# A change to a kernel

A Trainium2 kernel in raw Bass. Each change is traced through the code before it is run; then its result is given, and at the end why.

## The inputs

From the reference program:

~~~python
D_MODEL = 1024
BATCH = 1
SEQ = 256
DEPTH = 2
N_BRANCH = 4
MIX_W = 256
SGU_GROUPS = 4
SGU_CHUNK = 128
N_Q_HEADS = 4
N_KV_HEADS = 2
HEAD_DIM = 64
WINDOW = 128
ROT_DIM = HEAD_DIM // 4
ROPE_THETA = 500000.0
SHORT_CONV = 3
CONFORMER_CONV = 31
N_GROUPS = 4
EXPERTS_PER_GROUP = 4
N_EXPERTS = N_GROUPS * EXPERTS_PER_GROUP
TOP_K = 2
D_EXPERT = 256
EPS = 1e-6
IN_WIDTHS = (MIX_W, MIX_W,
             N_Q_HEADS * HEAD_DIM, N_KV_HEADS * HEAD_DIM, N_KV_HEADS * HEAD_DIM,
             MIX_W, MIX_W, MIX_W,
             MIX_W, MIX_W)
D_IN = sum(IN_WIDTHS)
kernel_name = 'hybrid_gated_branches_hier_moe'
_drawn_inputs = setup_inputs
def setup_inputs(seed: int = 0) -> dict:
    key = jax.random.key(seed)
    ks = jax.random.split(key, 32)
    L = DEPTH
    f32 = jnp.float32
    def nrm(k, shape, scale):
        return jax.random.normal(k, shape, dtype=f32) * scale
    def gain(k, shape):
        return 1.0 + nrm(k, shape, 0.02)
    return {
        'x': nrm(ks[0], (BATCH, SEQ, D_MODEL), 1.0),
        'positions': jnp.broadcast_to(jnp.arange(SEQ, dtype=jnp.int32)[None], (BATCH, SEQ)),
        'norm1_g': gain(ks[1], (L, D_MODEL)),
        'w_in': nrm(ks[2], (L, D_MODEL, D_IN), D_MODEL ** -0.5),
        'sgu_ln_g': gain(ks[3], (L, MIX_W)),
        'sgu_ln_b': nrm(ks[4], (L, MIX_W), 0.02),
        'sgu_w': nrm(ks[5], (L, SGU_GROUPS, SGU_CHUNK, SGU_CHUNK), SGU_CHUNK ** -0.5),
        'sgu_b': gain(ks[6], (L, SGU_GROUPS, SGU_CHUNK)),
        'q_norm_g': gain(ks[7], (L, HEAD_DIM)),
        'k_norm_g': gain(ks[8], (L, HEAD_DIM)),
        'sinks': nrm(ks[9], (L, N_Q_HEADS), 0.5),
        'conv3_w': nrm(ks[10], (L, SHORT_CONV, MIX_W), SHORT_CONV ** -0.5),
        'conv31_w': nrm(ks[11], (L, CONFORMER_CONV, MIX_W), CONFORMER_CONV ** -0.5),
        'conv31_b': nrm(ks[12], (L, MIX_W), 0.02),
        'cnorm_g': gain(ks[13], (L, MIX_W)),
        'cnorm_b': nrm(ks[14], (L, MIX_W), 0.02),
        'w_branch': nrm(ks[15], (L, N_BRANCH, MIX_W, D_MODEL), MIX_W ** -0.5),
        'w_gate': nrm(ks[16], (L, D_MODEL, N_BRANCH * D_MODEL), D_MODEL ** -0.5),
        'b_gate': nrm(ks[17], (L, N_BRANCH * D_MODEL), 0.02),
        'w_o': nrm(ks[18], (L, D_MODEL, D_MODEL), D_MODEL ** -0.5),
        'norm2_g': gain(ks[19], (L, D_MODEL)),
        'w_group': nrm(ks[20], (L, D_MODEL, N_GROUPS), D_MODEL ** -0.5),
        'b_group': nrm(ks[21], (L, N_GROUPS), 0.01),
        'w_expert': nrm(ks[22], (L, D_MODEL, N_EXPERTS), D_MODEL ** -0.5),
        'b_expert': nrm(ks[23], (L, N_EXPERTS), 0.01),
        'w_e_gate': nrm(ks[24], (L, N_EXPERTS, D_MODEL, D_EXPERT), D_MODEL ** -0.5),
        'w_e_up': nrm(ks[25], (L, N_EXPERTS, D_MODEL, D_EXPERT), D_MODEL ** -0.5),
        'w_e_down': nrm(ks[26], (L, N_EXPERTS, D_EXPERT, D_MODEL), D_EXPERT ** -0.5),
    }
def setup_inputs(seed=0):
    import zlib
    import numpy as np
    out = dict(_drawn_inputs(seed))
    spreads = {}
    factors = {'sgu_ln_g': 20.708,
     'sgu_ln_b': 13.836,
     'q_norm_g': 4.017,
     'k_norm_g': 6.623,
     'sinks': 69.518,
     'cnorm_g': 12.097,
     'cnorm_b': 12.986,
     'b_gate': 3.25,
     'b_group': 90.123,
     'b_expert': 20.924,
     'sgu_b': 5.951,
     'norm2_g': 3.518}
    for name, (base, spread) in spreads.items():
        noise = np.random.default_rng([zlib.crc32(name.encode()), seed]).standard_normal(out[name].shape)
        drawn = base * np.exp(spread * noise) if base else spread * noise
        out[name] = __import__('jax').numpy.asarray(drawn.astype(out[name].dtype))
    for name, factor in factors.items():
        out[name] = (out[name] * factor).astype(out[name].dtype)
    return out
~~~

## The kernel

This version passes the check below. Parts that the changes do not touch are left out, as marked.

~~~python
from contextlib import ExitStack
import numpy as np
import concourse.bass as bass
from concourse import mybir
F32 = mybir.dt.float32
F32R = mybir.dt.float32r
I32 = mybir.dt.int32
ALU = mybir.AluOpType
ACT = mybir.ActivationFunctionType
AX = mybir.AxisListType.X
P = 128
EPS = 1e-6
ROPE_THETA = 500000.0
NEG = -1.0e30
RAW = 4
PART = 4
UNIT = 2048
DMAS = 2
def trunk(nc, x_in, positions, norm1_g, w_in, sgu_ln_g, sgu_ln_b, sgu_w, sgu_b, q_norm_g, k_norm_g, sinks,
          conv3_w, conv31_w, conv31_b, cnorm_g, cnorm_b, w_branch, w_gate, b_gate, w_o,
          norm2_g, w_group, b_group, w_expert, b_expert, w_e_gate, w_e_up, w_e_down, out):
    DEPTH, D, D_IN = w_in.shape
    SEQ = x_in.shape[1]
    T = SEQ // P
    KT = D // P
    NBR, MIX = w_branch.shape[1], w_branch.shape[2]
    CT = MIX // P
    GS = sgu_w.shape[1]
    HD = q_norm_g.shape[1]
    NQ = sinks.shape[1]
    NKV = (D_IN - 7 * MIX - NQ * HD) // (2 * HD)
    NH = NQ + NKV
    ROT = HD // 4
    HALF = ROT // 2
    K3, K31 = conv3_w.shape[1], conv31_w.shape[1]
    NG = w_group.shape[2]
    NE = w_expert.shape[2]
    EPG = NE // NG
    F = w_e_gate.shape[3]
    FT = F // P
    NR = NG + NE
# ... lines 42 to 48 left out
    NA, NM = len(units_a), len(units_m)
    assert all(n % r == 0 for n in (NA, NM) for r in (RAW, PART))
    G0, Y0, O0 = 10, 26, 30
    GA = 6
    AHEAD = PART - 1
    def width(n, moe):
        kind, _, h = ("gu", 0, 0) if moe else units_a[n]
        return UNIT // 2 if kind == "in_last" or (kind == "out" and h == 1) else UNIT
    class At:
        def __init__(self, l, passes, moe):
            self.l, self.passes, self.moe = l, passes, moe
        def unit(self, n):
            return (self.l + 1) * NA + self.passes * NM + n if self.moe else self.l * NA + self.passes * NM + n
        def ring(self, n):
            return self.unit(n) + 1
        def slot(self, n, ring):
            return n % ring
        def landed(self, n):
            layers = self.l + 1 if self.moe else self.l
            return 16 * DMAS * (layers * (NA // RAW) + self.passes * (NM // RAW) + n // RAW + 1)
    with ExitStack() as ctx:
        def sb(name, shape, dt=F32):
            return ctx.enter_context(nc.sbuf_tensor(name, shape, dt))
        def sem(name):
            return ctx.enter_context(nc.semaphore(name))
# ... lines 74 to 79 left out
        xn = sb("xn", [P, T, KT, P])
# ... lines 81 to 88 left out
        bx = sb("bx", [P, CT, K3 - 1 + SEQ])
# ... lines 90 to 94 left out
        g2 = sb("g2", [P, KT])
# ... lines 96 to 102 left out
        NROW = K31 + 3 + K3
# ... lines 104 to 121 left out
        mhalf = sb("mhalf", [P, 16])
# ... lines 123 to 125 left out
        ssq = sb("ssq", [P, T])
        rstd = sb("rstd", [P, T])
        v_mu = sb("v_mu", [P, T])
        v_ss = sb("v_ss", [P, T])
        v_rs = sb("v_rs", [P, T])
        qkss = sb("qkss", [P, T * NH])
        qkrs = sb("qkrs", [P, T * NH])
# ... lines 133 to 135 left out
        def take(n):
            at_small[0] += n
            return small[:, at_small[0] - n:at_small[0]]
# ... lines 139 to 142 left out
        cwf = take(NG * 16).rearrange("p (g m) -> p g m", g=NG)
        cwt = take(2 * NG * EPG).rearrange("p (q e) -> p q e", e=EPG)
# ... lines 145 to 148 left out
        tab = sb("tab", [P, 3, 8], I32)
# ... lines 150 to 158 left out
        xg = flat_g[:, 0:4096].rearrange("p (k s) -> p k s", k=KT)
# ... lines 160 to 182 left out
        bank = [ctx.enter_context(nc.psum_tensor(f"bank{i}", [P, 512], F32)) for i in range(8)]
# ... lines 184 to 187 left out
        x_loaded, pos_loaded = sem("x_loaded"), sem("pos_loaded")
        par_g = sem("par_g")
        par_a, par_r = sem("par_a"), sem("par_r")
        consts = sem("consts")
        pool_consts = sem("pool_consts")
        stored = sem("stored")
        dve_step = sem("dve_step")
        names = {}
        def S(name):
            if name not in names:
                names[name] = sem(name)
            return names[name]
        DVE_STEPS = 159
        class Steps:
            def __init__(self, eng, s):
                self.eng, self.s, self.n = eng, s, 0
                self.base = 0
            def at(self, base):
                self.base, self.n = base, 0
            def do(self, ins):
                ins.then_inc(self.s, 1)
                self.n += 1
                self.eng.wait_ge(self.s, self.base + self.n)
            def mark(self, ins):
                ins.then_inc(self.s, 1)
                self.n += 1
                return self.n
            def upto(self, n):
                self.eng.wait_ge(self.s, self.base + n)
        block = ctx.enter_context(nc.Block())
        @block.sync
        def _(sp):
# ... lines 220 to 223 left out
            def norm_gains(l):
                sp.dma_start(g1[:, :], norm1_g[l].rearrange("(p c) -> p c", c=KT)).then_inc(par_g, 16)
            def mixer_parameters(l):
# ... lines 227 to 234 left out
                for w, k in ((conv31_w, K31), (conv31_b, 1), (cnorm_g, 1), (cnorm_b, 1), (conv3_w, K3)):
                    src = w[l] if k > 1 else w[l].unsqueeze(0)
                    sp.dma_start(rows[r:r + k, :], src).then_inc(par_a, 16)
                    r += k
                bgv = b_gate[l].rearrange("(n c) -> n c", c=512)
                sp.dma_start(bg_raw[0:8, :], bgv).then_inc(par_a, 16)
                sp.dma_start(bg_raw[8:16, :], bgv).then_inc(par_a, 16)
            def row(w, l):
                return w[l].unsqueeze(0).to_broadcast([P, w.shape[1]])
            def router_parameters(l):
                sp.dma_start(wr[:, :, 0:NG], w_group[l].rearrange("(p c) e -> p c e", c=KT)).then_inc(par_r, 16)
                sp.dma_start(wr[:, :, NG:NR], w_expert[l].rearrange("(p c) e -> p c e", c=KT)).then_inc(par_r, 16)
                sp.dma_start(rb[0:NG, :], b_group[l].unsqueeze(1)).then_inc(par_r, 16)
                sp.dma_start(rb[NG:NR, :], b_expert[l].unsqueeze(1)).then_inc(par_r, 16)
                sp.dma_start(g2[:, :], norm2_g[l].rearrange("(p c) -> p c", c=KT)).then_inc(par_r, 16)
# ... lines 250 to 286 left out
            def first_units(at, l):
                for n in range(AHEAD):
                    load(at, n, *units_a[n], l)
# ... lines 290 to 314 left out
                sp.wait_ge(S("gp_hi"), before + l + 1)
                router_parameters(nxt)
            for t in range(T):
                sp.wait_ge(S("x_out"), 2 * T * DEPTH + 2 * t + 2)
                sp.dma_start(out[0, P * t:P * t + P, :], x[:, t, :]).then_inc(stored, 16)
            sp.wait_ge(par_a, 16 * 14 * (DEPTH + 1))
            sp.wait_ge(par_g, 16 * (DEPTH + 1))
            sp.wait_ge(par_r, 16 * 5 * (DEPTH + 1))
            sp.wait_ge(stored, 16 * T)
        @block.gpsimd
        def _(pool):
            k = [0]
            def step(ins):
                ins.then_inc(pool_consts, 1)
                k[0] += 1
                pool.wait_ge(pool_consts, k[0])
            g = nc.gpsimd
            step(g.memset(ones[:, :], 1.0))
# ... lines 333 to 364 left out
                                 pattern=[[0, 1]], channel_multiplier=-1))
            step(g.affine_select(out=s12[:, 1:2], in_=s12[:, 1:2], compare_op=ALU.is_ge, fill=1.0, base=7,
                                 pattern=[[0, 1]], channel_multiplier=-1))
            for half in range(2):
                v = bsel_f[0:16, 0:512].rearrange("p (b s) -> p b s", b=4)
                if half:
                    pool.wait_ge(S("bsel_copied"), 1)
                step(g.memset(v, 0.0))
                for off in (0, 8):
                    step(g.affine_select(out=v, in_=v, compare_op=ALU.not_equal, fill=1.0, base=-off - 4 * half,
                                         pattern=[[-1, 4], [0, P]], channel_multiplier=1))
                g.memset(mhalf[:, :], -0.5).then_inc(consts, 1)
            def power(ready, n, dst, src, width, done, l):
                pool.wait_ge(S(ready), l + 1)
                g.tensor_tensor(dst, src, mhalf[:, 0:width], ALU.pow).then_inc(S(done), 1)
            pool.wait_ge(consts, 2)
            with pool.Fori(0, DEPTH) as l:
                power("n1_ms", 0, rstd[:, :], ssq[:, :], T, "n1_rs", l)
                power("v_ms", 0, v_rs[:, :], v_ss[:, :], T, "v_rs_done", l)
                power("qk_ms", 0, qkrs[:, :], qkss[:, :], T * NH, "qk_rs", l)
                power("n2_ms", 0, rstd[:, :], ssq[:, :], T, "n2_rs", l)
            pool.drain()
        @block.scalar
        def _(act):
            a = nc.scalar
            def hi(at, n):
                slot = at.slot(n, RAW)
                act.wait_ge(landed[slot], at.landed(n))
                act.wait_ge(unit_used, at.ring(n))
                w = width(n, at.moe)
                a.activation(w_hi[:, at.slot(n, PART), 0:w], raw[:, slot, 0:w], ACT.Copy).then_inc(hi_done, 1)
            def used(at, n):
                act.wait_ge(unit_used, at.unit(n) + PART + 1)
            def scale_rows(l, n, t):
                act.wait_ge(S(n + "_rs"), l + 1)
                a.activation(xn[:, t, :, :], x[:, t, :].rearrange("q (p c) -> q c p", c=KT), ACT.Identity,
                             scale=rstd[:, t:t + 1]).then_inc(S(n + "_xa"), 1)
            act.wait_ge(S("angles"), 1)
            a.activation(cos_sin[:, :, :, :], rope[:, 0, 0:2, 0:2, :], ACT.Sin).then_inc(S("rope_ready"), 1)
            act.wait_ge(x_loaded, 16 * T)
            for n in range(AHEAD):
                hi(At(0, 0, False), n)
            act.wait_ge(S("tab_zero"), 1)
            with act.Fori(0, DEPTH) as l:
                before = act.value_load(tab[0:1, 0, 7:8], min_val=0, max_val=DEPTH * (NG + 1))
                at = At(l, before, False)
                for t in range(T):
                    act.wait_ge(S("x_out"), 2 * T * l + 2 * t + 2)
                    a.activation(xn[:, t, :, :].rearrange("p k s -> p (k s)"), x[:, t, :], ACT.Square,
                                 accum_out=ssq[:, t:t + 1]).then_inc(S("n1_ssq"), 1)
                scale_rows(l, "n1", 0)
                act.wait_ge(par_g, 16 * (l + 1))
                for k in range(KT):
                    act.wait_ge(S("n1_t"), 4 * l + k // 2 + 1)
# ... lines 419 to 448 left out
                def gate(b):
                    used(at, G0 + 2 * b + 1)
                    for t in range(T):
                        if b == 6 and t == 0:
                            act.wait_ge(S("o_done"), l + 1)
                        a.activation(gates[:, b, t, :], bank[(2 * b + t + 1) % 4][:, :],
                                     ACT.Sigmoid).then_inc(S("gates_done"), 1)
# ... lines 456 to 523 left out
                for t in range(T):
                    act.wait_ge(S("x_mid"), 4 * l + 2 * t + 2)
                    a.activation(xn[:, t, :, :].rearrange("p k s -> p (k s)"), x[:, t, :], ACT.Square,
                                 accum_out=ssq[:, t:t + 1]).then_inc(S("n2_ssq"), 1)
                scale_rows(l, "n2", 0)
                act.wait_ge(par_r, 16 * 5 * (l + 1))
                for k in (0, 1, 4, 5):
                    act.wait_ge(S("n2_t"), 4 * l + k // 2 + 1)
                    a.activation(h32[:, k, :], bank[4 + k // 2][:, 256 * (k % 2):256 * (k % 2) + 256], ACT.Identity,
                                 scale=g2[:, k:k + 1]).then_inc(S("h32_act"), 1)
                for t in range(T):
                    if t == 0:
                        act.wait_ge(S("n2_xa"), l + 1)
                    else:
                        act.wait_ge(S("n2_xd"), l + 1)
                    a.activation(xt_hi[:, t, :, :], xn[:, t, :, :], ACT.Copy).then_inc(S("xt_hi_done"), 1)
                hi(at, 2)
                act.wait_ge(S("gd_done"), l + 1)
                a.activation(r4[:, 2, :, :].rearrange("p t g -> p (t g)"), r4[:, 1, :, :].rearrange("p t g -> p (t g)"),
                             ACT.Exp).then_inc(S("ge_done"), 1)
                for k in range(GA):
                    act.wait_ge(S("g_tp"), KT * l + k + 1)
                    a.activation(xg[:, k, :], bank[4 + k % 4][:, :], ACT.Identity,
                                 scale=g2[:, k:k + 1]).then_inc(S("g_act"), 1)
                    if k == 3:
                        act.wait_ge(S("dm_done"), l + 1)
                        a.activation(r1[:, 8, :], r1[:, 7, :], ACT.Exp).then_inc(S("x2_done"), 1)
                act.wait_ge(S("cmf_done"), l + 1)
                a.activation(cmr[:, :, 0:8], cmf[:, :, :], ACT.Copy).then_inc(S("cm_hi_done"), 1)
                act.wait_ge(S("tab_ready"), l + 1)
                act.wait_ge(S("g_dve"), (KT - GA) * (l + 1))
                act.wait_ge(S("g_act"), GA * (l + 1))
                a.activation(g_hi[:, :, :], xg[:, :, 0:P], ACT.Copy).then_inc(S("gp_hi"), 1)
                npass = act.value_load(tab[0:1, 0, 6:7], min_val=NG, max_val=NG + 1)
                with act.Fori(0, npass) as p:
                    tile = act.value_load(tab[0:1, 1, bass.ds(p + 1, 1)], min_val=0, max_val=NG - 1)
                    PP = before + p
                    at = At(l, PP, True)
                    def silu(e):
                        act.wait_ge(unit_used, at.unit((1, 3, 6, 9)[e]) + PART + 1)
                        a.activation(sil[:, e % 2, :], bank[6 + e % 2][:, 0:F], ACT.Silu).then_inc(S("sil_done"), 1)
                    def hidden(e):
                        act.wait_ge(S("hid_tp"), EPG * PP + e + 1)
                        a.activation(hd_hi[:, e % 2, :, :].rearrange("p f s -> p (f s)"), bank[6 + e % 2][:, 0:F],
                                     ACT.Copy).then_inc(S("hd_hi_done"), 1)
# ... lines 569 to 584 left out
                    silu(3)
                    a.activation(g_hi[:, :, :], xg[:, :, bass.ds(tile * P, P)], ACT.Copy).then_inc(S("gp_hi"), 1)
                    ahead = At(l, PP + 1, True)
                    hi(ahead, 0)
# ... lines 589 to 594 left out
                            used(at, 11)
                        a.activation(z_hi[:, 512 * h:512 * h + 512], bank[4 + h][:, :], ACT.Copy).then_inc(S("z_hi_done"), 1)
                    hi(ahead, 2)
        @block.vector
        def _(dve):
            v = nc.vector
            step = Steps(dve, dve_step)
            def lo(at, n):
                slot, part = at.slot(n, RAW), at.slot(n, PART)
                dve.wait_ge(hi_done, at.unit(n) + 1)
                w = width(n, at.moe)
                v.tensor_tensor(w_lo[:, part, 0:w], raw[:, slot, 0:w], w_hi[:, part, 0:w].bitcast(F32),
                                ALU.subtract).then_inc(split_done, 1)
            def bc(ap, shape, axis):
                return ap.unsqueeze(axis).to_broadcast(shape)
            v.memset(dpad[:, :, 0:K31 - 1], 0.0).then_inc(split_done, RAW)
            v.memset(bx[:, 0, 0:K3 - 1], 0.0).then_inc(unit_used, PART)
            v.memset(bx[:, 1, 0:K3 - 1], 0.0).then_inc(S("x_out"), 2 * T)
            step.do(v.memset(tab_f[:, :, :], 0.0))
            v.tensor_copy(tab[:, :, :], tab_f[:, :, :]).then_inc(S("tab_zero"), 1)
            dve.wait_ge(pos_loaded, 16)
            ang = rope[:, 0, 0:2, 0:2, :]
            cyc = rope[:, 1, 0:2, 0:2, :]
            posf = ssq
            step.do(v.tensor_copy(posf[:, :], posi[:, :]))
            inv = [float(np.float32(ROPE_THETA ** (-2.0 * j / ROT))) for j in range(HALF)]
            for j in range(HALF):
# ... lines 622 to 635 left out
            v.tensor_scalar(ang, ang, pi, -pi, ALU.min, ALU.max).then_inc(S("angles"), 1)
            dve.wait_ge(pool_consts, 14)
            for i in range(3):
                step.do(v.tensor_copy(tab_f[:, i, 0:NG], widx[:, 1, :]))
            n_first = step.n
            def rstd_input(l, n):
                dve.wait_ge(S(n + "_ssq"), T * (l + 1))
                v.tensor_scalar(ssq[:, :], ssq[:, :], 1.0 / D, EPS, ALU.mult, ALU.add).then_inc(S(n + "_ms"), 1)
            def scale_rows(l, n, t):
                dve.wait_ge(S(n + "_rs"), l + 1)
                v.tensor_scalar(xn[:, t, :, :], x[:, t, :].rearrange("q (p c) -> q c p", c=KT), rstd[:, t:t + 1], None,
                                ALU.mult).then_inc(S(n + "_xd"), 1)
            for n in range(AHEAD):
                lo(At(0, 0, False), n)
                if n < 2:
                    dve.wait_ge(pool_consts, 24 + 3 * n)
                    v.tensor_copy(bsel[:, 4 * n:4 * n + 4, :].rearrange("p b s -> p (b s)"),
                                  bsel_f[0:16, 0:512]).then_inc(S("bsel_copied"), 1)
            with dve.Fori(0, DEPTH) as l:
                before = dve.value_load(tab[0:1, 0, 7:8], min_val=0, max_val=DEPTH * (NG + 1))
                step.at(n_first + DVE_STEPS * l)
                at = At(l, before, False)
                rstd_input(l, "n1")
                scale_rows(l, "n1", 1)
                for k in range(KT):
                    dve.wait_ge(S("h_hi_done"), KT * l + 2 * (k // 2) + 2)
                    v.scalar_tensor_tensor(out=h_lo[:, k, :], in0=bank[4 + k // 2][:, 256 * (k % 2):256 * (k % 2) + 256],
# ... lines 663 to 682 left out
                step.do(v.tensor_reduce(v_ss[:, :], v_sq, AX, ALU.add))
                v.tensor_scalar(v_ss[:, :], v_ss[:, :], 1.0 / MIX, EPS, ALU.mult, ALU.add).then_inc(S("v_ms"), 1)
                lo(at, 6)
                dve.wait_ge(S("v_rs_done"), l + 1)
                for t in range(T):
                    step.do(v.scalar_tensor_tensor(out=v_n[:, t, :], in0=v_n[:, t, :], scalar=v_rs[:, t:t + 1],
# ... lines 689 to 695 left out
                v.tensor_scalar(qkss[:, :], qkss[:, :], 1.0 / HD, EPS, ALU.mult, ALU.add).then_inc(S("qk_ms"), 1)
# ... lines 697 to 824 left out
                def conformer_low():
                    dve.wait_ge(S("y_hi_done"), 4 * (l + 1))
                    v.tensor_tensor(y_lo[:, 3, :], d_sig[:, :, :].rearrange("p c s -> p (c s)"),
                                    y_hi[:, 3, :].bitcast(F32), ALU.subtract).then_inc(S("y_lo_done"), 1)
                def merge(n):
                    dve.wait_ge(S("gates_done"), 16 * l + 4 * n + 4)
                    def add(i):
                        t, h = i // 2, i % 2
                        dst = merged[:, t, 512 * h:512 * h + 512]
                        dve.wait_ge(S("y_evac"), 16 * l + 4 * n + i + 1)
                        if n > 1:
                            dve.wait_ge(S("m_add"), 12 * l + 4 * (n - 2) + i + 1)
                        v.tensor_tensor(dst, dst, gates[:, 2 * n + h, t, :], ALU.add).then_inc(S("m_add"), 1)
                    for i in range(4):
                        t, h = i // 2, i % 2
# ... lines 840 to 844 left out
                        dst = merged[:, t, 512 * h:512 * h + 512] if n == 0 else gt
                        v.tensor_tensor(dst, bank[4 * (n % 2) + i][:, :], gt, ALU.mult).then_inc(S("y_evac"), 1)
                        if n == NBR - 1:
                            add(i)
# ... lines 849 to 864 left out
                at_m = At(l, before, True)
                lo(at_m, 0)
                lo(at_m, 1)
                used(NA - 1)
                for i in range(4):
                    xs = x[:, i // 2, 512 * (i % 2):512 * (i % 2) + 512]
                    v.tensor_tensor(xs, bank[4 + i][:, :], xs, ALU.add).then_inc(S("x_mid"), 1)
                at = at_m
                rstd_input(l, "n2")
# ... lines 874 to 884 left out
                dve.wait_ge(S("lt_done"), l + 1)
                v.tensor_scalar(lt[:, :], bank[0][0:NR, 0:SEQ], rb[:, 0:1], None, ALU.add).then_inc(S("lt_sb"), 1)
                dve.wait_ge(S("lg_tp"), l + 1)
                step.do(v.tensor_copy(lg[:, :, :], bank[1][:, 0:T * NR].rearrange("p (t r) -> p t r", t=T)))
# ... lines 889 to 891 left out
                wi = lambda i: bc(widx[:, i, :], [P, T, NG], 1)
                def first_max(dst, val, m, i):
                    step.do(v.tensor_reduce(m, val, AX, ALU.max))
                    step.do(v.tensor_tensor(dst, val, b4(m), ALU.is_equal))
                    step.do(v.tensor_tensor(dst, dst, wi(0), ALU.mult))
                    step.do(v.tensor_reduce(r1[:, i, :], dst, AX, ALU.max))
                    step.do(v.tensor_tensor(dst, dst, b4(r1[:, i, :]), ALU.is_equal))
# ... lines 899 to 955 left out
                step.do(v.tensor_tensor(tab_f[:, 0, 7:8], tab_f[:, 0, 7:8], tab_f[:, 0, 6:7], ALU.add))
                v.tensor_copy(tab[:, :, :], tab_f[:, :, :]).then_inc(S("tab_ready"), 1)
                dve.wait_ge(S("posb_done"), l + 1)
                step.do(v.tensor_copy(posb[:, :], bank[3][:, 0:SEQ]))
                dve.wait_ge(S("cw_done"), l + 1)
                step.do(v.tensor_copy(cwf[:, :, :], bank[0][:, 0:NG * 16].rearrange("p (g n) -> p g n", g=NG)))
                step.do(v.tensor_tensor(cwt[:, :, :].rearrange("p (m g) e -> p g m e", m=2),
                                        cwf[:, :, 0:8].rearrange("p g (m e) -> p g m e", m=2),
                                        cwf[:, :, 8:16].rearrange("p g (m e) -> p g m e", m=2), ALU.add))
                for k in range(GA, KT):
                    if k == KT - 1:
                        dve.wait_ge(S("tab_ready"), l + 1)
                    dve.wait_ge(S("g_tp"), KT * l + k + 1)
                    v.tensor_scalar(xg[:, k, :], bank[4 + k % 4][:, :], g2[:, k:k + 1], None, ALU.mult).then_inc(S("g_dve"), 1)
                assert step.n == DVE_STEPS, ("dve steps of a layer", step.n)
                npass = dve.value_load(tab[0:1, 0, 6:7], min_val=NG, max_val=NG + 1)
                dve.wait_ge(S("gp_hi"), before + l + 1)
                v.tensor_tensor(g_lo[:, :, :], xg[:, :, 0:P], g_hi[:, :, :].bitcast(F32), ALU.subtract).then_inc(S("gp_lo"), 1)
                v.memset(sel_t.bitcast(F32), 0.0).then_inc(S("selt_done"), 1)
                with dve.Fori(0, npass) as p:
                    tile = dve.value_load(tab[0:1, 1, bass.ds(p, 1)], min_val=0, max_val=NG - 1)
                    tile_next = dve.value_load(tab[0:1, 1, bass.ds(p + 1, 1)], min_val=0, max_val=NG - 1)
                    cw = dve.value_load(tab[0:1, 2, bass.ds(p, 1)], min_val=0, max_val=2 * NG - 1)
                    PP = before + p
                    at = At(l, PP, True)
                    cwf2 = cwt.rearrange("p q e -> p (q e)")
                    def hidden(e):
                        dve.wait_ge(S("sil_done"), EPG * PP + e + 1)
                        v.scalar_tensor_tensor(out=hid[:, e % 2, :], in0=sil[:, e % 2, :],
                                               scalar=cwf2[:, bass.ds(cw * EPG + e, 1)], in1=bank[6 + e % 2][:, F:2 * F],
                                               op0=ALU.mult, op1=ALU.mult).then_inc(S("hid_done"), 1)
                    def hidden_lo(e):
                        dve.wait_ge(S("hd_hi_done"), EPG * PP + e + 1)
                        v.tensor_tensor(hd_lo[:, e % 2, :, :].rearrange("p f s -> p (f s)"), bank[6 + e % 2][:, 0:F],
                                        hd_hi[:, e % 2, :, :].rearrange("p f s -> p (f s)").bitcast(F32),
                                        ALU.subtract).then_inc(S("hd_lo_done"), 1)
# ... lines 992 to 1021 left out
                    lo(ahead, 2)
                dve.wait_ge(S("scattered"), before + npass + l + 1)
                for i in range(4):
                    xs = x[:, i // 2, 512 * (i % 2):512 * (i % 2) + 512]
                    v.tensor_tensor(xs, bank[i][:, :], xs, ALU.add).then_inc(S("x_out"), 1)
                dve.wait_ge(S("x_out"), 2 * T * (l + 2))
        @block.tensor
        def _(pe):
            mm = nc.tensor.matmul
            tp = nc.tensor.transpose
            def ready(at, n):
                pe.wait_ge(split_done, at.unit(n) + RAW + 1)
            def three(ps, a2, b2, first, last, shared=False):
                mm(ps, a2[0], b2[0], start=first, stop=False, skip_group_check=shared)
                mm(ps, a2[1], b2[0], start=False, stop=False, skip_group_check=shared)
                return mm(ps, a2[0], b2[1], start=False, stop=last, skip_group_check=shared)
            def parts(at, n, shape, **kw):
                s = at.slot(n, PART)
                return [w[:, s, :].rearrange(shape, **kw) for w in (w_hi, w_lo)]
            def both(pair, *ix):
                return [w[(slice(None),) + ix] for w in pair]
            H = [h_hi, h_lo]
            pe.wait_ge(consts, 2)
            pe.wait_ge(S("tab_zero"), 1)
            with pe.Fori(0, DEPTH) as l:
                before = pe.value_load(tab[0:1, 0, 7:8], min_val=0, max_val=DEPTH * (NG + 1))
# ... lines 1048 to 1063 left out
                last.then_inc(S("cols_tp"), 1)
                def tokens(job, b2, k, t, first, last, col=0, n=512, shared=False):
                    return three(bank[job][:, col:col + n], both(H, k, slice(P * t, P * t + P)), b2, first, last, shared)
                def channels(job, wp, k, kk, f, first, last):
                    fb = f % 2
                    return three(bank[job][:, 256 * fb:256 * fb + 256], both(wp, kk, slice(P * f, P * f + P)),
                                 both(H, k), first and fb == 0, last, True)
# ... lines 1071 to 1135 left out
                def score(ps, h, tq, tk):
                    r = slice(HD * (h // 2), HD * (h // 2) + HD)
                    return mm(ps, qk_t[r, tq, P * (h % 2):P * (h % 2) + P], qk_t[r, tk, 2 * P:3 * P], start=True, stop=True)
# ... lines 1139 to 1196 left out
                Y = [y_hi, y_lo]
# ... lines 1198 to 1225 left out
                for j, (_, k0, tiles) in enumerate(units_a[O0:]):
# ... lines 1227 to 1232 left out
                            t, h = i // 2, i % 2
                            last = three(bank[4 + i][:, :], both(H, k, slice(P * t, P * t + P)),
                                         both(wp, c, slice(512 * h, 512 * h + 512)), k == 0, k == KT - 1)
                    last.then_inc(unit_used, 1)
                pe.wait_ge(S("n2_xa"), l + 1)
                pe.wait_ge(S("n2_xd"), l + 1)
                for k in range(KT):
# ... lines 1240 to 1258 left out
                mm(bank[2][:, 2 * NG:3 * NG], ones[:, :], r4[:, 3, 0, :], start=True, stop=False)
                mm(bank[2][:, 2 * NG:3 * NG], ones[:, :], r4[:, 3, 1, :], start=False, stop=True).then_inc(S("rank_done"), 1)
                pe.wait_ge(S("sel_done"), T * (l + 1))
                pe.wait_ge(S("xt_lo_done"), T * (l + 1))
                for k in range(KT):
                    if k >= 4:
                        pe.wait_ge(S("g_act"), GA * l + k - 4 + 1)
                    for i in range(2 * T):
                        last = mm(bank[4 + k % 4][:, :], (xt_hi, xt_lo)[i % 2][:, i // 2, k, :], sel[:, i // 2, :],
                                  start=i == 0, stop=i == 2 * T - 1)
                    last.then_inc(S("g_tp"), 1)
                    if k == 3:
                        pe.wait_ge(S("diag_done"), T * (l + 1))
# ... lines 1272 to 1276 left out
                        last = mm(bank[0][:, 16 * g:16 * g + 16], sel[:, t, P * g:P * g + P], cmr[:, t, :],
                                  start=t == 0, stop=t == T - 1)
                last.then_inc(S("cw_done"), 1)
                pe.wait_ge(S("g_act"), GA * (l + 1))
                pe.wait_ge(S("g_dve"), (KT - GA) * (l + 1))
                pe.wait_ge(S("tab_ready"), l + 1)
                for i in range(4):
                    mm(bank[i][:, :], bsel[0:4, 4, :], bsel[0:4, 0:4, :].rearrange("p b s -> p (b s)"), start=True, stop=False,
                       skip_group_check=True)
                def scatter():
                    for i in range(4):
                        t, h = i // 2, i % 2
                        for zz in (z_hi, z_lo):
                            last = mm(bank[i][:, :], sel_t[:, P * t:P * t + P], zz[:, 512 * h:512 * h + 512],
                                      start=False, stop=zz is z_lo, skip_group_check=True)
                    last.then_inc(S("scattered"), 1)
                npass = pe.value_load(tab[0:1, 0, 6:7], min_val=NG, max_val=NG + 1)
                with pe.Fori(0, npass) as p:
                    PP = before + p
                    at = At(l, PP, True)
                    pe.wait_ge(S("gp_lo"), PP + l + 1)
                    G = [g_hi, g_lo]
                    HD_ = [hd_hi, hd_lo]
                    def gate_up(e, h, n):
                        ready(at, n)
                        wp = parts(at, n, "p (w c f) -> p w c f", w=2, c=4)
                        for c in range(4):
                            k = 4 * h + c
                            last = three(bank[6 + e % 2][:, :].rearrange("p (w f) -> p w f", w=2), both(G, k),
                                         [w[:, :, c, :] for w in wp], k == 0, k == KT - 1)
                        last.then_inc(unit_used, 1)
                    def hidden_tp(e):
                        pe.wait_ge(S("hid_done"), EPG * PP + e + 1)
                        for f in range(FT):
                            last = tp(bank[6 + e % 2][:, P * f:P * f + P], hid[:, e % 2, P * f:P * f + P], ident[:, :])
                        last.then_inc(S("hid_tp"), 1)
                    def down(e, n):
                        ready(at, n)
                        pe.wait_ge(S("hd_lo_done"), EPG * PP + e + 1)
                        wp = parts(at, n, "p (c m) -> p c m", c=FT)
                        for h in range(2):
                            if e == EPG - 1 and h == 1:
                                last.then_inc(S("y_bank"), 1)
                            for f in range(FT):
                                last = three(bank[4 + h][:, :], both(HD_, e % 2, f), both(wp, f, slice(512 * h, 512 * h + 512)),
                                             e == 0 and f == 0, e == EPG - 1 and f == FT - 1)
                        last.then_inc(unit_used, 1)
# ... lines 1324 to 1343 left out
_INS = ['x', 'positions', 'norm1_g', 'w_in', 'sgu_ln_g', 'sgu_ln_b', 'sgu_w', 'sgu_b', 'q_norm_g', 'k_norm_g', 'sinks',
        'conv3_w', 'conv31_w', 'conv31_b', 'cnorm_g', 'cnorm_b', 'w_branch', 'w_gate', 'b_gate', 'w_o',
        'norm2_g', 'w_group', 'b_group', 'w_expert', 'b_expert', 'w_e_gate', 'w_e_up', 'w_e_down']
def kernel(**inputs):
# ... lines 1348 to 1351 left out
    for name in _INS:
        a = np.ascontiguousarray(inputs[name])
        arrays[f"in_{name}"] = a
        args.append(nc.dram_tensor(f"in_{name}", a.shape, mybir.dt.from_np(a.dtype), kind="ExternalInput").ap())
    args.append(nc.dram_tensor("out_x", inputs["x"].shape, F32, kind="ExternalOutput").ap())
# ... lines 1357 to 1360 left out
~~~

## The check

Each version is built for the chip and then run in the instruction-level simulator with its race detector on. The run must end, and the outputs must be finite and agree with the reference within bounds. A version can fail by a data race, a semaphore race, a deadlock, NaN or inf, wrong values, a read of memory that it has not written, or a refusal by the build. The simulator fills memory that was never written with NaN and refuses most reads of bytes that still belong to an earlier tile.

## Change 1, to the kernel above

~~~diff
--- before.py
+++ after.py
@@ -49,7 +49,6 @@
     NA, NM = len(units_a), len(units_m)
     assert all(n % r == 0 for n in (NA, NM) for r in (RAW, PART))
     G0, Y0, O0 = 10, 26, 30
-    GA = 6
     AHEAD = PART - 1
     def width(n, moe):
         kind, _, h = ("gu", 0, 0) if moe else units_a[n]
@@ -188,7 +187,6 @@
         x_loaded, pos_loaded = sem("x_loaded"), sem("pos_loaded")
         par_g = sem("par_g")
         par_a, par_r = sem("par_a"), sem("par_r")
-        consts = sem("consts")
         pool_consts = sem("pool_consts")
         stored = sem("stored")
         dve_step = sem("dve_step")
@@ -197,7 +195,7 @@
             if name not in names:
                 names[name] = sem(name)
             return names[name]
-        DVE_STEPS = 159
+        DVE_STEPS = 158
         class Steps:
             def __init__(self, eng, s):
                 self.eng, self.s, self.n = eng, s, 0
@@ -315,7 +313,7 @@
                 sp.wait_ge(S("gp_hi"), before + l + 1)
                 router_parameters(nxt)
             for t in range(T):
-                sp.wait_ge(S("x_out"), 2 * T * DEPTH + 2 * t + 2)
+                sp.wait_ge(S("x_out"), 2 * T * (DEPTH - 1) + 2 * t + 2)
                 sp.dma_start(out[0, P * t:P * t + P, :], x[:, t, :]).then_inc(stored, 16)
             sp.wait_ge(par_a, 16 * 14 * (DEPTH + 1))
             sp.wait_ge(par_g, 16 * (DEPTH + 1))
@@ -365,24 +363,24 @@
                                  pattern=[[0, 1]], channel_multiplier=-1))
             step(g.affine_select(out=s12[:, 1:2], in_=s12[:, 1:2], compare_op=ALU.is_ge, fill=1.0, base=7,
                                  pattern=[[0, 1]], channel_multiplier=-1))
+            step(g.memset(mhalf[:, :], -0.5))
+            def power(ready, dst, src, width, done, l):
+                pool.wait_ge(S(ready), l + 1)
+                g.tensor_tensor(dst, src, mhalf[:, 0:width], ALU.pow).then_inc(S(done), 1)
             for half in range(2):
                 v = bsel_f[0:16, 0:512].rearrange("p (b s) -> p b s", b=4)
                 if half:
+                    power("n1_ms", rstd[:, :], ssq[:, :], T, "n1_rs", 0)
                     pool.wait_ge(S("bsel_copied"), 1)
                 step(g.memset(v, 0.0))
                 for off in (0, 8):
                     step(g.affine_select(out=v, in_=v, compare_op=ALU.not_equal, fill=1.0, base=-off - 4 * half,
                                          pattern=[[-1, 4], [0, P]], channel_multiplier=1))
-                g.memset(mhalf[:, :], -0.5).then_inc(consts, 1)
-            def power(ready, n, dst, src, width, done, l):
-                pool.wait_ge(S(ready), l + 1)
-                g.tensor_tensor(dst, src, mhalf[:, 0:width], ALU.pow).then_inc(S(done), 1)
-            pool.wait_ge(consts, 2)
             with pool.Fori(0, DEPTH) as l:
-                power("n1_ms", 0, rstd[:, :], ssq[:, :], T, "n1_rs", l)
-                power("v_ms", 0, v_rs[:, :], v_ss[:, :], T, "v_rs_done", l)
-                power("qk_ms", 0, qkrs[:, :], qkss[:, :], T * NH, "qk_rs", l)
-                power("n2_ms", 0, rstd[:, :], ssq[:, :], T, "n2_rs", l)
+                power("v_ms", v_rs[:, :], v_ss[:, :], T, "v_rs_done", l)
+                power("qk_ms", qkrs[:, :], qkss[:, :], T * NH, "qk_rs", l)
+                power("n2_ms", rstd[:, :], ssq[:, :], T, "n2_rs", l)
+                power("n1_ms", rstd[:, :], ssq[:, :], T, "n1_rs", l + 1)
             pool.drain()
         @block.scalar
         def _(act):
@@ -401,18 +399,20 @@
                              scale=rstd[:, t:t + 1]).then_inc(S(n + "_xa"), 1)
             act.wait_ge(S("angles"), 1)
             a.activation(cos_sin[:, :, :, :], rope[:, 0, 0:2, 0:2, :], ACT.Sin).then_inc(S("rope_ready"), 1)
+            def square(t):
+                a.activation(xn[:, t, :, :].rearrange("p k s -> p (k s)"), x[:, t, :], ACT.Square,
+                             accum_out=ssq[:, t:t + 1]).then_inc(S("n1_ssq"), 1)
             act.wait_ge(x_loaded, 16 * T)
-            for n in range(AHEAD):
+            for t in range(T):
+                square(t)
+            hi(At(0, 0, False), 0)
+            scale_rows(0, "n1", 0)
+            for n in range(1, AHEAD):
                 hi(At(0, 0, False), n)
             act.wait_ge(S("tab_zero"), 1)
             with act.Fori(0, DEPTH) as l:
                 before = act.value_load(tab[0:1, 0, 7:8], min_val=0, max_val=DEPTH * (NG + 1))
                 at = At(l, before, False)
-                for t in range(T):
-                    act.wait_ge(S("x_out"), 2 * T * l + 2 * t + 2)
-                    a.activation(xn[:, t, :, :].rearrange("p k s -> p (k s)"), x[:, t, :], ACT.Square,
-                                 accum_out=ssq[:, t:t + 1]).then_inc(S("n1_ssq"), 1)
-                scale_rows(l, "n1", 0)
                 act.wait_ge(par_g, 16 * (l + 1))
                 for k in range(KT):
                     act.wait_ge(S("n1_t"), 4 * l + k // 2 + 1)
@@ -541,7 +541,7 @@
                 act.wait_ge(S("gd_done"), l + 1)
                 a.activation(r4[:, 2, :, :].rearrange("p t g -> p (t g)"), r4[:, 1, :, :].rearrange("p t g -> p (t g)"),
                              ACT.Exp).then_inc(S("ge_done"), 1)
-                for k in range(GA):
+                for k in range(KT):
                     act.wait_ge(S("g_tp"), KT * l + k + 1)
                     a.activation(xg[:, k, :], bank[4 + k % 4][:, :], ACT.Identity,
                                  scale=g2[:, k:k + 1]).then_inc(S("g_act"), 1)
@@ -551,8 +551,7 @@
                 act.wait_ge(S("cmf_done"), l + 1)
                 a.activation(cmr[:, :, 0:8], cmf[:, :, :], ACT.Copy).then_inc(S("cm_hi_done"), 1)
                 act.wait_ge(S("tab_ready"), l + 1)
-                act.wait_ge(S("g_dve"), (KT - GA) * (l + 1))
-                act.wait_ge(S("g_act"), GA * (l + 1))
+                act.wait_ge(S("g_act"), KT * (l + 1))
                 a.activation(g_hi[:, :, :], xg[:, :, 0:P], ACT.Copy).then_inc(S("gp_hi"), 1)
                 npass = act.value_load(tab[0:1, 0, 6:7], min_val=NG, max_val=NG + 1)
                 with act.Fori(0, npass) as p:
@@ -595,6 +594,10 @@
                             used(at, 11)
                         a.activation(z_hi[:, 512 * h:512 * h + 512], bank[4 + h][:, :], ACT.Copy).then_inc(S("z_hi_done"), 1)
                     hi(ahead, 2)
+                for t in range(T):
+                    act.wait_ge(S("x_out"), 2 * T * l + 2 * t + 2)
+                    square(t)
+                scale_rows(l + 1, "n1", 0)
         @block.vector
         def _(dve):
             v = nc.vector
@@ -609,13 +612,13 @@
                 return ap.unsqueeze(axis).to_broadcast(shape)
             v.memset(dpad[:, :, 0:K31 - 1], 0.0).then_inc(split_done, RAW)
             v.memset(bx[:, 0, 0:K3 - 1], 0.0).then_inc(unit_used, PART)
-            v.memset(bx[:, 1, 0:K3 - 1], 0.0).then_inc(S("x_out"), 2 * T)
+            v.memset(bx[:, 1, 0:K3 - 1], 0.0)
             step.do(v.memset(tab_f[:, :, :], 0.0))
             v.tensor_copy(tab[:, :, :], tab_f[:, :, :]).then_inc(S("tab_zero"), 1)
             dve.wait_ge(pos_loaded, 16)
             ang = rope[:, 0, 0:2, 0:2, :]
             cyc = rope[:, 1, 0:2, 0:2, :]
-            posf = ssq
+            posf = v_mu
             step.do(v.tensor_copy(posf[:, :], posi[:, :]))
             inv = [float(np.float32(ROPE_THETA ** (-2.0 * j / ROT))) for j in range(HALF)]
             for j in range(HALF):
@@ -645,18 +648,19 @@
                 dve.wait_ge(S(n + "_rs"), l + 1)
                 v.tensor_scalar(xn[:, t, :, :], x[:, t, :].rearrange("q (p c) -> q c p", c=KT), rstd[:, t:t + 1], None,
                                 ALU.mult).then_inc(S(n + "_xd"), 1)
+            rstd_input(0, "n1")
             for n in range(AHEAD):
                 lo(At(0, 0, False), n)
+                if n == 1:
+                    scale_rows(0, "n1", 1)
                 if n < 2:
-                    dve.wait_ge(pool_consts, 24 + 3 * n)
+                    dve.wait_ge(pool_consts, 25 + 3 * n)
                     v.tensor_copy(bsel[:, 4 * n:4 * n + 4, :].rearrange("p b s -> p (b s)"),
                                   bsel_f[0:16, 0:512]).then_inc(S("bsel_copied"), 1)
             with dve.Fori(0, DEPTH) as l:
                 before = dve.value_load(tab[0:1, 0, 7:8], min_val=0, max_val=DEPTH * (NG + 1))
                 step.at(n_first + DVE_STEPS * l)
                 at = At(l, before, False)
-                rstd_input(l, "n1")
-                scale_rows(l, "n1", 1)
                 for k in range(KT):
                     dve.wait_ge(S("h_hi_done"), KT * l + 2 * (k // 2) + 2)
                     v.scalar_tensor_tensor(out=h_lo[:, k, :], in0=bank[4 + k // 2][:, 256 * (k % 2):256 * (k % 2) + 256],
@@ -865,8 +869,11 @@
                 at_m = At(l, before, True)
                 lo(at_m, 0)
                 lo(at_m, 1)
-                used(NA - 1)
                 for i in range(4):
+                    if i == 0:
+                        dve.wait_ge(S("o_half"), l + 1)
+                    elif i == 2:
+                        used(NA - 1)
                     xs = x[:, i // 2, 512 * (i % 2):512 * (i % 2) + 512]
                     v.tensor_tensor(xs, bank[4 + i][:, :], xs, ALU.add).then_inc(S("x_mid"), 1)
                 at = at_m
@@ -959,19 +966,16 @@
                 step.do(v.tensor_copy(posb[:, :], bank[3][:, 0:SEQ]))
                 dve.wait_ge(S("cw_done"), l + 1)
                 step.do(v.tensor_copy(cwf[:, :, :], bank[0][:, 0:NG * 16].rearrange("p (g n) -> p g n", g=NG)))
-                step.do(v.tensor_tensor(cwt[:, :, :].rearrange("p (m g) e -> p g m e", m=2),
-                                        cwf[:, :, 0:8].rearrange("p g (m e) -> p g m e", m=2),
-                                        cwf[:, :, 8:16].rearrange("p g (m e) -> p g m e", m=2), ALU.add))
-                for k in range(GA, KT):
-                    if k == KT - 1:
-                        dve.wait_ge(S("tab_ready"), l + 1)
-                    dve.wait_ge(S("g_tp"), KT * l + k + 1)
-                    v.tensor_scalar(xg[:, k, :], bank[4 + k % 4][:, :], g2[:, k:k + 1], None, ALU.mult).then_inc(S("g_dve"), 1)
+                v.tensor_tensor(cwt[:, :, :].rearrange("p (m g) e -> p g m e", m=2),
+                                cwf[:, :, 0:8].rearrange("p g (m e) -> p g m e", m=2),
+                                cwf[:, :, 8:16].rearrange("p g (m e) -> p g m e", m=2), ALU.add).then_inc(S("cw_read"), 1)
                 assert step.n == DVE_STEPS, ("dve steps of a layer", step.n)
-                npass = dve.value_load(tab[0:1, 0, 6:7], min_val=NG, max_val=NG + 1)
+                dve.wait_ge(S("cw_read"), l + 1)
+                dve.wait_ge(S("tab_ready"), l + 1)
                 dve.wait_ge(S("gp_hi"), before + l + 1)
                 v.tensor_tensor(g_lo[:, :, :], xg[:, :, 0:P], g_hi[:, :, :].bitcast(F32), ALU.subtract).then_inc(S("gp_lo"), 1)
                 v.memset(sel_t.bitcast(F32), 0.0).then_inc(S("selt_done"), 1)
+                npass = dve.value_load(tab[0:1, 0, 6:7], min_val=NG, max_val=NG + 1)
                 with dve.Fori(0, npass) as p:
                     tile = dve.value_load(tab[0:1, 1, bass.ds(p, 1)], min_val=0, max_val=NG - 1)
                     tile_next = dve.value_load(tab[0:1, 1, bass.ds(p + 1, 1)], min_val=0, max_val=NG - 1)
@@ -1024,7 +1028,8 @@
                 for i in range(4):
                     xs = x[:, i // 2, 512 * (i % 2):512 * (i % 2) + 512]
                     v.tensor_tensor(xs, bank[i][:, :], xs, ALU.add).then_inc(S("x_out"), 1)
-                dve.wait_ge(S("x_out"), 2 * T * (l + 2))
+                rstd_input(l + 1, "n1")
+                scale_rows(l + 1, "n1", 1)
         @block.tensor
         def _(pe):
             mm = nc.tensor.matmul
@@ -1041,7 +1046,7 @@
             def both(pair, *ix):
                 return [w[(slice(None),) + ix] for w in pair]
             H = [h_hi, h_lo]
-            pe.wait_ge(consts, 2)
+            pe.wait_ge(pool_consts, 25)
             pe.wait_ge(S("tab_zero"), 1)
             with pe.Fori(0, DEPTH) as l:
                 before = pe.value_load(tab[0:1, 0, 7:8], min_val=0, max_val=DEPTH * (NG + 1))
@@ -1233,6 +1238,8 @@
                             t, h = i // 2, i % 2
                             last = three(bank[4 + i][:, :], both(H, k, slice(P * t, P * t + P)),
                                          both(wp, c, slice(512 * h, 512 * h + 512)), k == 0, k == KT - 1)
+                            if k == KT - 1 and i == 1:
+                                last.then_inc(S("o_half"), 1)
                     last.then_inc(unit_used, 1)
                 pe.wait_ge(S("n2_xa"), l + 1)
                 pe.wait_ge(S("n2_xd"), l + 1)
@@ -1262,7 +1269,7 @@
                 pe.wait_ge(S("xt_lo_done"), T * (l + 1))
                 for k in range(KT):
                     if k >= 4:
-                        pe.wait_ge(S("g_act"), GA * l + k - 4 + 1)
+                        pe.wait_ge(S("g_act"), KT * l + k - 4 + 1)
                     for i in range(2 * T):
                         last = mm(bank[4 + k % 4][:, :], (xt_hi, xt_lo)[i % 2][:, i // 2, k, :], sel[:, i // 2, :],
                                   start=i == 0, stop=i == 2 * T - 1)
@@ -1277,8 +1284,7 @@
                         last = mm(bank[0][:, 16 * g:16 * g + 16], sel[:, t, P * g:P * g + P], cmr[:, t, :],
                                   start=t == 0, stop=t == T - 1)
                 last.then_inc(S("cw_done"), 1)
-                pe.wait_ge(S("g_act"), GA * (l + 1))
-                pe.wait_ge(S("g_dve"), (KT - GA) * (l + 1))
+                pe.wait_ge(S("cw_read"), l + 1)
                 pe.wait_ge(S("tab_ready"), l + 1)
                 for i in range(4):
                     mm(bank[i][:, :], bsel[0:4, 4, :], bsel[0:4, 0:4, :].rearrange("p b s -> p (b s)"), start=True, stop=False,
~~~

### Trace

1. The hunks in order.
 - `GA` and semaphore `consts` go.
 - `DVE_STEPS` becomes 158.
 - The SP store waits on `x_out` lose one 2T.
 - Pool: `mhalf` becomes one `step`, and the first `n1` power moves before the loop, with later ones at the loop's end.
 - Act: `square` and `scale_rows` for `n1` move to the prologue and the layer's end. Act evacuates all KT of `xg`.
 - DVE: the `bx[:, 1]` memset loses its increment. `posf` becomes `v_mu`. `n1` work moves likewise. `x_mid` is gated by `o_half`. The `cwt` add posts `cw_read`, and the `g_dve` work goes.
 - PE: waits on `pool_consts` 25, posts `o_half`, uses KT in the `g_act` count, and waits on `cw_read`.

2. `GA`, `consts`, `g_dve`. Every printed use is altered. T=2, KT=8, NG=4, DEPTH=2. Hidden lines count as untouched, so no dangling name is visible.

3. `DVE_STEPS`. One `step.do` (the `cwt` add) becomes a plain instruction, so 159−1=158 agrees with the assert. `n_first` is unchanged, and `rstd_input` and `scale_rows` use no `step`.

4. `x_out` counts. The memset's +4 is gone, so layer 0 raises it to 4 and layer 1 to 8. SP waits for 4+2=6 and 8. Act at the end of layer l waits for 4l+2 and 4l+4: 2, 4, then 6, 8. The DVE adds go i=0,1 for t=0 and i=2,3 for t=1, so each value means that half is done. Only DVE increments this semaphore, so no other increment can meet the wait.

5. `v.memset(bx[:, 1, 0:K3 - 1], 0.0)` posts nothing. Could a reader see it unfinished? The next DVE instruction is `step.do(v.memset(tab_f...))`, whose completion DVE waits for. The Trainium skill calls this queue strict FIFO and says one intervening Vector instruction already removes a stale read. Every later DVE post follows that wait, and the taps come far later.

6. `pool_consts`. The old wait of 24 after three steps of half 0 means 21 steps before it. The `mhalf` step is number 22, half 0 ends at 25, half 1 at 28. DVE waits `25 + 3 * n`: 25 and 28. The early wait of 14 lies before the insertion. PE's 25 covers `mhalf` and every constant made earlier; steps 26 to 28 touch only `bsel_f`, which DVE copies. All increments come from Pool, each waited for before the next.

7. Can the prologue deadlock?
 - Act: `angles`, Sin, `x_loaded`, squares (`n1_ssq`=2), `hi(0)`, then waits `n1_rs`≥1.
 - DVE: after `angles`, waits `pool_consts` 14, then `rstd_input(0)` waits `n1_ssq`≥2 and posts `n1_ms`=1; `lo(0)` needs `hi_done` 1, which Act posts before its blocking wait; then 25, copy, `bsel_copied`=1.
 - Pool: steps to 25, the power on `n1_ms`≥1, posts `n1_rs`=1, then waits `bsel_copied`≥1, then 28.
 - Act scales and does `hi(1)`, `hi(2)`. DVE `lo(1)` gets `hi_done` 2, then scales, then gets 28.
 The chain has no cycle. `hi(0)` needs `unit_used`≥1, and a DVE memset posted 4 earlier.

8. Prologue data. Act writes `ssq` early; the old `posf = ssq` would have clashed with that, and `posf = v_mu` moves it to a [P, T] buffer of the same shape. `v_mu` is written before it is read as `posf`. DVE reads `x` in `scale_rows(0, "n1", 1)` after `n1_rs`, which follows Act's `x_loaded` wait. `mhalf` is complete before the power, since `step` waits.

9. End of layer l. Act waits `x_out`, squares into `xn` and `ssq`, `n1_ssq` reaches 2(l+2). DVE `rstd_input(l + 1)` waits `T * (l + 2)`: 4 at l=0, 6 at l=1. Pool waits `n1_ms` ≥ l+2 and posts `n1_rs`=l+2, which is what both scalers need. The last layer runs it once more with posters for every wait.
 Is the removed `dve.wait_ge(S("x_out"), 2 * T * (l + 2))` missed? DVE rereads `x` only after `n1_rs`, and Act posted its second `n1_ssq` of the pass, which DVE's wait needs, only after all four adds completed. The old `rstd` was read by the `n2` scalers, whose results PE consumed long before Pool writes again. The SP store and these passes only read `x`.

10. `o_half`. `if k == KT - 1 and i == 1: last.then_inc(S("o_half"), 1)` fires once per layer, at k=7, after banks 4 and 5 have their final matmuls. The skill states matmuls complete in program order. Then DVE reads banks 4 and 5 while PE writes 6 and 7: separate banks, no collision. i=2 takes `used(NA - 1)` before banks 6 and 7. `last` for i=3 carries `unit_used`, a different instruction.
 The early `x_mid` of 4l+2 lets Act square `x[:, 0]` into `xn[:, 0]` while PE finishes the output. The printed output matmuls read `H` and the weights, not `xn`. The second square waits 4l+4, after `used`.

11. `xg` on Act alone. For k=4..7 PE waits `g_act` 8l+1 to 8l+4, freeing banks 4 to 7 in turn. Act posts 8 per layer. At k=3 Act waits `dm_done`; its k=4..5 already followed that wait. k=6 and 7 need only `g_tp` 7 and 8, which PE can issue after `g_act` 3 and 4. `cm_hi_done` follows and cannot hold those matmuls back, as the cw matmuls stand after the k loop. `xg[:, 6:8]` is written earlier than before; whether another view of `flat_g` is live there stands in omitted lines 150 to 182. `g2` is reloaded only after `gp_hi`, which follows Act's `g_act` wait.

12. `cw_read`. PE dropped `g_act` and `g_dve` before `mm(bank[i]...)` on banks 0 to 3. Bank 0 is last read by the `cwf` copy, a `step.do` before the `cwt` add that posts `cw_read`; bank 3 by `posb`, earlier still; bank 1 by `lg`. Banks 4 to 7 are first written in the pass after `gp_lo`, which follows `gp_hi` and hence Act's `g_act` wait. So those reads are closed too. DVE waits `cw_read` itself before `cwt` becomes a scalar operand, and waits `tab_ready` before the moved `npass` load.

13. Weighing. Counts, bank handovers and the three-engine handshakes all close. The riskiest new access is DVE's read of banks 4 and 5 while PE still works, closed by `last.then_inc(S("o_half"), 1)` together with `used(NA - 1)` at i=2. The remaining doubt is a hidden alias of `xn` or `flat_g`. The forecast is that the version passes.

Verdict before the run: it passes the check (chance of passing: 83 in 100).

### Result

The version passed the check.

## Why change 1 passed

A near version deadlocked:

~~~text
DeadlockException: Deadlock detected!
simulate(): machine quiescent with 12 timeline(s) still parked — deadlock:
  Core 0: PL waits for DVE, DVE waits for PL.
  The program has branches, so an instruction said to be still to come may never run.
  Core 0: PL is stuck at I-1008 (Memset, kernel.py:371): bsel_copied (Sem121) is 0 and must be >= 1. DVE I-1753 (TensorCopy, kernel.py:660) would add 1, but comes 1 instruction after I-1751, where DVE is stuck; 1 more instruction would add to it.
[cut]
~~~

From that version to this one (the hunks that bear on the fault; 2 others are left out):

~~~diff
--- before.py
+++ after.py
@@ -365,7 +364,12 @@
             step(g.affine_select(out=s12[:, 1:2], in_=s12[:, 1:2], compare_op=ALU.is_ge, fill=1.0, base=7,
                                  pattern=[[0, 1]], channel_multiplier=-1))
+            step(g.memset(mhalf[:, :], -0.5))
+            def power(ready, dst, src, width, done, l):
+                pool.wait_ge(S(ready), l + 1)
+                g.tensor_tensor(dst, src, mhalf[:, 0:width], ALU.pow).then_inc(S(done), 1)
             for half in range(2):
                 v = bsel_f[0:16, 0:512].rearrange("p (b s) -> p b s", b=4)
                 if half:
+                    power("n1_ms", rstd[:, :], ssq[:, :], T, "n1_rs", 0)
                     pool.wait_ge(S("bsel_copied"), 1)
                 step(g.memset(v, 0.0))
@@ -373,15 +377,9 @@
                     step(g.affine_select(out=v, in_=v, compare_op=ALU.not_equal, fill=1.0, base=-off - 4 * half,
                                          pattern=[[-1, 4], [0, P]], channel_multiplier=1))
-                g.memset(mhalf[:, :], -0.5).then_inc(consts, 1)
-            def power(ready, n, dst, src, width, done, l):
-                pool.wait_ge(S(ready), l + 1)
-                g.tensor_tensor(dst, src, mhalf[:, 0:width], ALU.pow).then_inc(S(done), 1)
-            pool.wait_ge(consts, 2)
-            power("n1_ms", 0, rstd[:, :], ssq[:, :], T, "n1_rs", 0)
             with pool.Fori(0, DEPTH) as l:
-                power("v_ms", 0, v_rs[:, :], v_ss[:, :], T, "v_rs_done", l)
-                power("qk_ms", 0, qkrs[:, :], qkss[:, :], T * NH, "qk_rs", l)
-                power("n2_ms", 0, rstd[:, :], ssq[:, :], T, "n2_rs", l)
-                power("n1_ms", 0, rstd[:, :], ssq[:, :], T, "n1_rs", l + 1)
+                power("v_ms", v_rs[:, :], v_ss[:, :], T, "v_rs_done", l)
+                power("qk_ms", qkrs[:, :], qkss[:, :], T * NH, "qk_rs", l)
+                power("n2_ms", rstd[:, :], ssq[:, :], T, "n2_rs", l)
+                power("n1_ms", rstd[:, :], ssq[:, :], T, "n1_rs", l + 1)
             pool.drain()
         @block.scalar
@@ -654,8 +652,8 @@
             for n in range(AHEAD):
                 lo(At(0, 0, False), n)
-                if n == 0:
+                if n == 1:
                     scale_rows(0, "n1", 1)
                 if n < 2:
-                    dve.wait_ge(pool_consts, 24 + 3 * n)
+                    dve.wait_ge(pool_consts, 25 + 3 * n)
                     v.tensor_copy(bsel[:, 4 * n:4 * n + 4, :].rearrange("p b s -> p (b s)"),
                                   bsel_f[0:16, 0:512]).then_inc(S("bsel_copied"), 1)
~~~

The place most likely to break is the start-up, where Pool and DVE each need something from the other. DVE's `scale_rows(0, "n1", 1)` waits for `n1_rs`, which Pool's `n1` power posts; Pool's second half waits for `bsel_copied`, which DVE's copy posts.

In the near version the power stood after the `half` loop, and `if n == 0:` put `scale_rows` before DVE's first copy. Pool therefore stopped at `bsel_copied (Sem121) is 0 and must be >= 1`, with `n1_rs` still to be posted beyond it. DVE was stuck at I-1751, likely the `n1_rs` wait, just before the copy I-1753 that would have added 1.

Two lines now break that cycle. `power("n1_ms", rstd[:, :], ssq[:, :], T, "n1_rs", 0)` stands before `pool.wait_ge(S("bsel_copied"), 1)`, and its only wait is on `n1_ms`, posted by `rstd_input(0, "n1")` before DVE's loop. `if n == 1:` puts the first copy before `scale_rows`. By the code either move alone would open the cycle; that is not run.

The early power needs `mhalf` finished, so `step(g.memset(mhalf[:, :], -0.5))` precedes it, and the counts become 25 and 28. The rule comes from the code and the message: two waits must not each stand ahead of the post that the other one needs.

On a chip. No chip run of this version is shown, and a pass in the simulator leaves that open.

The trace in hindsight. Step 7 decided it: it walked Act, DVE and Pool through the prologue and found no cycle, the very place where the near version stopped. The counts recount: 21 + 1 + 3 = 25, then 28; `x_out` 4 and 8; `n1_ssq` 4 and 6; 159 − 1 = 158.

Step 8's "would have clashed with that" is not supported: Act's squares follow `act.wait_ge(S("angles"), 1)`, posted after the `posf` loop, whose body is left out.

Step 12 lists banks 0, 1 and 3 but omits bank 2, whose reader is in left-out lines. Step 11 left a `flat_g` alias open; the pass settles that doubt, and bank 2, for the simulator only.

To carry over. When work is hoisted into a prologue where two engines hand over in both directions, walk each in-order queue and check that no two waits each stand ahead of the post that the other one needs. Recount the shared step semaphore after each inserted step.
